# A change to a kernel

A Trainium2 kernel in raw Bass. Each change is traced through the code before it is run; then its result is given, and at the end why.

## The inputs

From the reference program:

~~~python
D_MODEL = 1024
BATCH = 1
SEQ = 256
DEPTH = 2
MEM_LEN = 256
HEAD_DIM = 128
A_HEADS = 8
B_HEADS = 8
A_WIDTH = A_HEADS * HEAD_DIM
B_WIDTH = B_HEADS * HEAD_DIM
EVEN_WIDTH = A_WIDTH + B_WIDTH
EVEN_IN = 3 * A_WIDTH + 3 * B_WIDTH + EVEN_WIDTH
C_WIDTH = D_MODEL
C_BLOCKS = 8
C_BLOCK_DIM = C_WIDTH // C_BLOCKS
CONV_WIDTH = 4
RG_C = 8.0
D_HEADS = 8
D_WIDTH = D_HEADS * HEAD_DIM
ODD_WIDTH = C_WIDTH + D_WIDTH
ODD_IN = C_WIDTH + 3 * D_WIDTH + ODD_WIDTH
HGRN_CHUNK = 32
RET_CHUNK = 64
MOBA_BLOCK = 256
MOBA_TOPK = 3
MOBA_QCHUNK = 16
ROPE_THETA = 500000.0
ROPE_DIM = HEAD_DIM // 4
RET_THETA = 10000.0
XA_HEADS = 4
XA_HEAD_DIM = 128
XA_WIDTH = XA_HEADS * XA_HEAD_DIM
N_EVEN = (DEPTH + 1) // 2
N_ODD = DEPTH // 2
EPS = 1e-6
kernel_name = 'hybrid_hgrn2_moba_rglru_retention'
~~~

The reference program's inputs, by name, type and shape:

~~~text
x: float32 [1, 256, 1024]
mem: float32 [1, 256, 1024]
positions: int32 [1, 256]
hgrn_lb_logits: float32 [3, 1024]
ev_norm: float32 [1, 1024]
ev_w_in: float32 [1, 1024, 8192]
ev_hgrn_gain: float32 [1, 1024]
ev_w_out: float32 [1, 2048, 1024]
od_norm: float32 [1, 1024]
od_w_in: float32 [1, 1024, 6144]
od_conv_w: float32 [1, 4, 1024]
od_conv_b: float32 [1, 1024]
od_rg_wa: float32 [1, 8, 128, 128]
od_rg_ba: float32 [1, 1024]
od_rg_wx: float32 [1, 8, 128, 128]
od_rg_bx: float32 [1, 1024]
od_rg_lambda: float32 [1, 1024]
od_ret_gain: float32 [1, 1024]
od_ret_bias: float32 [1, 1024]
od_w_out: float32 [1, 2048, 1024]
xa_norm: float32 [2, 1024]
xa_mem_norm: float32 [2, 1024]
xa_wq: float32 [2, 1024, 512]
xa_wkv: float32 [2, 1024, 1024]
xa_wo: float32 [2, 512, 1024]
final_norm: float32 [1024]
~~~

## The kernel

This version passes the check below. Parts that the changes do not touch are left out, as marked.

~~~python
from contextlib import ExitStack
import numpy as np
import concourse.bass as bass
from concourse import mybir
F32 = mybir.dt.float32
F32R = mybir.dt.float32r
I32 = mybir.dt.int32
ALU = mybir.AluOpType
ACT = mybir.ActivationFunctionType
AX_X = mybir.AxisListType.X
P = 128
S = 256
D = 1024
KC = D // P
T = S // P
# ... lines 16 to 36 left out
SLABS = []
for _g in range(2):
    SLABS += [("A", "f", "F", _g), ("A", "i", "T", _g), ("A", "q", "F", _g), ("A", "z", "F", _g)]
for _g in range(2):
# ... lines 41 to 43 left out
for _g in range(2):
    SLABS += [("C", "x", "F", _g), ("C", "z", "F", _g)]
for _g in range(2):
# ... lines 47 to 50 left out
def slab(stage, part, g=0):
    return [n for n, s in enumerate(SLABS) if s[0] == stage and s[1] == part and s[3] == g][0]
TURN = {}
_t = 0
for _n, (_stage, _part, _kind, _g) in enumerate(SLABS):
    if _stage[:3] == "OUT" and _part[0] == 1:
        TURN[_n] = TURN[_n - 2]
# ... lines 58 to 63 stand in the diff
            return ctx.enter_context(nc.sbuf_tensor(name, shape, dt))
        def sem(name):
            return ctx.enter_context(nc.semaphore(name))
# ... lines 67 to 69 left out
        xT_hi = sb("xT_hi", [P, KC, S], F32R)
        xT_lo = sb("xT_lo", [P, KC, S], F32R)
        y_hi = sb("y_hi", [P, 2 * KC, S], F32R)
        y_lo = sb("y_lo", [P, 2 * KC, S], F32R)
        x_sb = sb("x_residual", [P, T, D])
        memT = sb("memT", [P, KC, S])
        W = sb("work", [P, 6, 1024])
# ... lines 77 to 84 left out
        ident = sb("ident", [P, P])
# ... lines 86 to 99 left out
        st = sb("stats", [P, 64])
        def wview(i, n=1):
            return W[:, i:i + n, :].rearrange("p a b -> p (a b)")
        mem_rows = shared[:, :].rearrange("p (t d) -> p t d", t=T)
# ... lines 104 to 107 left out
        fgain = wview(1)
        kx = scan_mask[:, :].rearrange("p (h t) -> p h t", h=4)
        proj = [ctx.enter_context(nc.psum_tensor(f"proj{i}", [P, 512], F32)) for i in range(4)]
        head = [ctx.enter_context(nc.psum_tensor(f"head{i}", [P, 512], F32)) for i in range(4)]
        first_landed = [sem(f"first_landed{q}") for q in range(4)]
        w_landed = [sem(f"w_landed{i}") for i in range(2)]
# ... lines 114 to 122 stand in the diff
        pos_landed = sem("pos_landed")
        rg_landed = [sem(f"rg_landed{g}") for g in range(2)]
        fgain_landed = sem("fgain_landed")
        out_landed = sem("out_landed")
# ... lines 127 to 140 left out
        row_normed = sem("row_normed")
        sumsq = sem("sumsq")
        inv_ready = sem("inv_ready")
        rstd_ready = sem("rstd_ready")
        normed = sem("normed")
        turned = sem("turned")
        memT_ready = sem("memT_ready")
        xT_hi_ready = sem("xT_hi_ready")
        xT_lo_ready = sem("xT_lo_ready")
        mn_hi_ready = sem("mn_hi_ready")
        mn_lo_ready = sem("mn_lo_ready")
        x_added = sem("x_added")
# ... lines 153 to 156 left out
        y_hi_ready = sem("y_hi_ready")
        y_lo_ready = sem("y_lo_ready")
# ... lines 159 to 188 left out
        igate_ready = sem("igate_ready")
        decay_ready = sem("decay_ready")
# ... lines 191 to 198 left out
        last_root = sem("last_root")
# ... lines 200 to 205 stand in the diff
            return W[:, i, :].rearrange("p (h r c) -> p h r c", h=4, r=4)
# ... lines 207 to 209 left out
        def dram_slab(n):
            stage, part, kind, g = SLABS[n]
# ... lines 212 to 223 left out
            layer = int(stage[2])
# ... lines 225 to 230 left out
        def raw_quarter(n, q):
            kind = SLABS[n][2]
# ... lines 233 to 239 left out
        def ring_quarter(ring, n, q):
            return ring[:, q, :].rearrange("p (k c) -> p k c", k=KC if SLABS[n][2] == "F" else 2)
        def bank(n, u, half=0):
            return proj[2 * ((TURN[n] + half) % 2) + u]
        def free_of(n, u, half=0):
# ... lines 245 to 255 stand in the diff
            return blocks(2)
        block = ctx.enter_context(nc.Block())
        @block.sync
        def _(sp):
            for t in range(T):
                sp.dma_start(x_sb[:, t, :], I["x"][0][P * t:P * t + P, :]).then_inc(x_landed[t], 16)
            def first_quarter(q):
                sp.dma_start(raw_quarter(0, q), dram_slab(0)[:, :, P * q:P * q + P]).then_inc(first_landed[q], 16)
            for q in range(4):
                first_quarter(q)
            for n in range(1, NSLAB):
                if n == 2:
                    sp.dma_start(const[:], I["shape_constants"]).then_inc(pos_landed, 16)
                    sp.dma_start(memT[:, 0, :].bitcast(I32), I["positions"].broadcast_to([P, S])).then_inc(pos_landed, 16)
                if n >= 2:
                    sp.wait_ge(lo_ready, 4 * (n - 1))
                if n == slab("B", "z", 0):
                    sp.dma_start(mem_rows, I["mem"][0].rearrange("(t p) d -> p t d", p=P)).then_inc(mem_landed, 16)
                if n == slab("C", "x", 0):
                    for m, name in enumerate(("od_rg_wa", "od_rg_wx")):
                        for g in range(2):
                            sp.dma_start(rg_w[:, 2 * g + m], I[name][0][4 * g:4 * g + 4].rearrange(
                                "h i j -> i h j")).then_inc(rg_landed[g], 16)
                sp.dma_start(raw[:, n % 2, :].rearrange("p (k c) -> p k c", k=4 if SLABS[n][2] == "W" else KC),
                             dram_slab(n)).then_inc(w_landed[n % 2], 16)
# ... lines 281 to 292 stand in the diff
            pool.memset(ident[:], 0.0)
            pool.drain()
            pool.affine_select(out=ident[:], in_=ident[:], compare_op=ALU.not_equal, fill=1.0, base=0,
# ... lines 296 to 298 left out
            for name, rows in PARAM_ROWS[1:]:
                src = I[name]
                src = (src.rearrange("(k p) -> k p", p=P) if len(src.shape) == 1 else
# ... lines 302 to 305 left out
                pool.dma_start(prm_rows[r - P * t:r - P * t + rows, t, :], src).then_inc(prm_landed, 16)
            pool.wait_ge(hi_ready, 1)
            pool.tensor_tensor(ring_quarter(w_lo, 0, 0), raw_quarter(0, 0), ring_quarter(w_hi, 0, 0).bitcast(F32),
                               ALU.subtract).then_inc(first_lo, 1)
# ... lines 310 to 324 left out
                               pattern=[[1, S]], channel_multiplier=-1)
# ... lines 326 to 336 stand in the diff
                pool.tensor_tensor(half_decay[:, :, 0:4:3, :], f[:, :, 2:5:2, :], f[:, :, 3:6:2, :], ALU.mult)
# ... lines 338 to 344 left out
                                   f[:, :, 1:8:4, :].broadcast_to([P, 4, 2, 64]), ALU.mult)
# ... lines 346 to 368 stand in the diff
                n, q = divmod(4 * n + q + 3, 4)
                if n >= NSLAB:
                    return
                if n == 0:
                    act.wait_ge(first_landed[q], 16)
                elif q == 0:
                    act.wait_ge(w_landed[n % 2], 16 * ((n + 1) // 2))
                if n >= 1:
                    act.wait_ge(quarter_used, 4 * (n - 1) + q + 1)
                act.activation(ring_quarter(w_hi, n, q), raw_quarter(n, q), ACT.Copy).then_inc(hi_ready, 1)
            def square_half(i, src, c):
                if i > 1 and c == 0:
                    act.wait_ge(inv_ready, i - 1)
                for t in range(T):
                    act.drain()
                    last = act.activation(junk[:, 0:512], src[:, t, 512 * c:512 * c + 512], ACT.Square,
                                          accum_out=st[:, 2 * c + t:2 * c + t + 1])
                last.then_inc(sumsq, 1)
            def root(i):
                act.wait_ge(inv_ready, i)
# ... lines 389 to 397 stand in the diff
                    act.activation(y_hi[:, k, :], memT[:, k, :], ACT.Copy,
                                   scale=param("xa_mem_norm", KC * layer + k)).then_inc(mn_hi_ready, 1)
            def silu(n):
                i = {"A": 0, "B": 2, "C": 4, "D": 6}[SLABS[n][0]] + SLABS[n][3]
# ... lines 402 to 409 left out
            def copy_bank(n, u, dst, s):
                filled(act, n, u)
                act.activation(dst, bank(n, u)[:], ACT.Copy).then_inc(s, 1)
# ... lines 413 to 416 left out
            def y_high(i):
                G = i % 4
                act.wait_ge(y_ready, i + 1)
                act.activation(y_hi[:, 4 * G:4 * G + 4, :], y_src(i), ACT.Copy).then_inc(y_hi_ready, 1)
            def row_factor(t):
# ... lines 422 to 425 left out
                act.activation(st[:, 4 + t:5 + t], st[:, t:t + 1], ACT.Sqrt, scale=1.0 / D,
                               bias=st[:, 60:61]).then_inc(row_root, 1)
# ... lines 428 to 500 left out
            def softmax_exp(i, h, moba):
                act.wait_ge(row_max, i)
                for t in range(T):
# ... lines 504 to 508 left out
                    src = pr if moba else head[h][:, 256 * t:256 * t + 256]
                    act.activation(pr, src, ACT.Exp, bias=st[:, 24 + c:25 + c], scale=SCALE,
                                   accum_out=st[:, 32 + c:33 + c]).then_inc(probs, 1)
            def turn_rows_packed(n, u, w, s):
                filled(act, n, u)
                if w == 0 and u == 0:
                    act.wait_ge(k_ready, SLABS[n][3])
# ... lines 516 to 519 left out
            def stage_b(g):
# ... lines 521 to 535 left out
                else:
# ... lines 537 to 547 stand in the diff
                ahead(v, 0)
# ... lines 549 to 560 stand in the diff
                ahead(z, 1)
# ... lines 562 to 570 left out
            def cross_high(layer, u):
                act.wait_ge(o_psum, 8 + 2 * layer + (4 if layer else 0) + u + 1)
                act.activation(y_hi[:, KC + 2 * u:KC + 2 * u + 2, :], head[u][:].rearrange("p (h t) -> p h t", h=2),
                               ACT.Copy).then_inc(y_hi_ready, 1)
            def query(nq, h):
                act.wait_ge(quarter_used, 4 * nq + h + 1)
                act.activation(blocks(0)[:, h, :], bank(nq, h % 2, h // 2)[:, 0:S], ACT.Copy).then_inc(q_rows, 1)
                act.drain().then_inc(free_of(nq, h % 2, h // 2), 1)
            def first_cross():
                nk, nq, nv, no = (slab("XA0", c) for c in "kqvo")
# ... lines 581 to 609 left out
            def last_cross():
                nv, nq, no = (slab("XA1", c) for c in "vqo")
# ... lines 612 to 775 left out
            def stage_d(g):
# ... lines 777 to 825 left out
                for u in range(2):
                    act.wait_ge(o_psum, 10 + 2 * g + u + 1)
                    act.activation(W[:, 5, 512 * u:512 * u + 512], head[u][:], ACT.Square).then_inc(o_square, 1)
# ... lines 829 to 836 left out
            def last_square(t, c):
                act.wait_ge(x_added, 12 + 2 * t + c + 1)
                act.drain()
                act.activation(junk[:, 0:512], x_sb[:, t, 512 * c:512 * c + 512], ACT.Square,
                               accum_out=st[:, 2 * c + t:2 * c + t + 1]).then_inc(last_sumsq, 1)
            def root_of_tile(t):
                act.wait_ge(first_half_ms, t + 1)
                act.drain()
                act.activation(st[:, 6 + t:7 + t], st[:, 2 + t:3 + t], ACT.Sqrt, scale=1.0 / D,
                               bias=st[:, 4 + t:5 + t]).then_inc(last_root, 1)
            def scaled(t, c):
                act.wait_ge(last_rstd, t + 1)
                act.activation(x_sb[:, t, 512 * c:512 * c + 512], W[:, 2 + t, 512 * c:512 * c + 512], ACT.Copy,
                               scale=st[:, 8 + t:9 + t]).then_inc(fin_act, 1)
            last_square(0, 0)
# ... lines 852 to 862 stand in the diff
            def ahead(n, q):
                n, q = divmod(4 * n + q + 3, 4)
                if n >= NSLAB:
                    return
# ... lines 867 to 882 stand in the diff
                                                 st[:, 6 + t:7 + t], None, ALU.mult)
# ... lines 884 to 891 stand in the diff
                for k in ks:
                    dve.wait_ge(mn_hi_ready, KC * use + k + 1)
                    dve.scalar_tensor_tensor(out=y_lo[:, k, :], in0=memT[:, k, :],
                                             scalar=param("xa_mem_norm", KC * layer + k),
                                             in1=y_hi[:, k, :].bitcast(F32),
                                             op0=ALU.mult, op1=ALU.subtract).then_inc(mn_lo_ready, 1)
            def add_turn(n, c, half=0):
                for t in range(T):
                    filled(dve, n, t, half)
                    dve.tensor_tensor(x_sb[:, t, 512 * c:512 * c + 512], bank(n, t, half)[:],
                                      x_sb[:, t, 512 * c:512 * c + 512], ALU.add).then_inc(x_added, 1)
# ... lines 903 to 914 left out
            for t in range(T):
# ... lines 916 to 918 left out
                for c in range(2):
                    dve.tensor_scalar(mem_rows[:, t, 512 * c:512 * c + 512], x_sb[:, t, 512 * c:512 * c + 512],
                                      st[:, 6 + t:7 + t], None, ALU.mult).then_inc(row_normed, 1)
# ... lines 922 to 925 left out
            dve.tensor_tensor(ring_quarter(w_lo, 0, 1), raw_quarter(0, 1), ring_quarter(w_hi, 0, 1).bitcast(F32),
                              ALU.subtract).then_inc(lo_ready, 2)
# ... lines 928 to 1012 left out
            def gated_a(g):
# ... lines 1014 to 1020 left out
                dve.tensor_tensor(blocks(4), blocks(4), zs[:], ALU.mult).then_inc(y_ready, 1)
            def stage_a(g):
# ... lines 1023 to 1053 left out
                dve.tensor_tensor(wview(0), wview(1), wview(0), ALU.mult).then_inc(kinv_ready, 1)
                ahead(q, 0)
# ... lines 1056 to 1062 stand in the diff
                                      ALU.mult).then_inc(qdec_ready, 1)
                    if u == 0:
# ... lines 1065 to 1079 left out
                for h in range(4):
                    dve.wait_ge(att_psum, 4 * g + h + 1)
                    dve.copy_predicated(att[:, h, :], seen[:], head[h][:, 0:3 * P]).then_inc(att_ready, 1)
                ahead(z, 2)
                ahead(z, 3)
            def rope_moba(w, ready, done, cnt, n, q):
# ... lines 1086 to 1093 left out
                dve.drain()
                for h in range(4):
# ... lines 1096 to 1101 stand in the diff
                    for t in range(T):
                        c = 2 * h + t
# ... lines 1104 to 1131 left out
            def stage_b(g):
# ... lines 1133 to 1136 left out
                ahead(q, 3)
# ... lines 1138 to 1158 stand in the diff
                softmax_max(4 * g + 2, 1, True)
# ... lines 1160 to 1168 left out
            def cross_low(i, u):
                dve.wait_ge(y_hi_ready, i)
                dve.tensor_tensor(y_lo[:, KC + 2 * u:KC + 2 * u + 2, :], head[u][:].rearrange("p (h t) -> p h t", h=2),
                                  y_hi[:, KC + 2 * u:KC + 2 * u + 2, :].bitcast(F32), ALU.subtract
                                  ).then_inc(y_lo_ready, 1)
            def first_cross():
                nk, nq, nv, no = (slab("XA0", c) for c in "kqvo")
# ... lines 1176 to 1199 left out
            def last_cross():
                nv, nq, no = (slab("XA1", c) for c in "vqo")
# ... lines 1202 to 1222 left out
            def out_stage(name, layer, use):
# ... lines 1224 to 1226 left out
                if layer:
                    gated_d(1)
                ahead(n, 2)
# ... lines 1230 to 1237 stand in the diff
                mn_low(layer, use, range(4, 8))
# ... lines 1239 to 1263 left out
            def conv(g, u):
                cxp = wview(0, 2)[:, 0:4 * (S + 3)].rearrange("p (h t) -> p h t", h=4)
                xf = conv_out(g)
# ... lines 1267 to 1271 left out
                for j in range(1, 4):
                    dve.drain()
                    for h in (2 * u, 2 * u + 1):
                        last = dve.scalar_tensor_tensor(out=xf[:, h, :], in0=cxp[:, h, j:j + S],
# ... lines 1276 to 1283 stand in the diff
            def gated_c(g):
# ... lines 1285 to 1292 left out
            def stage_c(g):
                cx, z = slab("C", "x", g), slab("C", "z", g)
                if g == 0:
                    cxp = wview(0, 2)[:, 0:4 * (S + 3)].rearrange("p (h t) -> p h t", h=4)
                    dve.memset(cxp[:, :, 0:3], 0.0)
# ... lines 1298 to 1303 stand in the diff
                conv(g, 1)
# ... lines 1305 to 1311 left out
            def rope_full(n, u, w, done, i):
                dve.wait_ge(halves_swapped, i)
                src = bank(n, u)[:].rearrange("p (h t) -> p h t", h=2)
                dst = blocks(w)[:, 2 * u:2 * u + 2, :]
                tmp = rope_tmp[:, 2 * u:2 * u + 2, :]
                dve.tensor_tensor(dst, src, trig[:, 0:1, :].broadcast_to([P, 2, S]), ALU.mult)
                dve.tensor_tensor(tmp, tmp, trig[:, 1:2, :].broadcast_to([P, 2, S]), ALU.mult)
                dve.drain().then_inc(free_of(n, u), 1)
# ... lines 1320 to 1327 stand in the diff
                                             op0=ALU.mult, op1=ALU.mult)
# ... lines 1329 to 1335 left out
            def decayed(g, hs):
                for h in hs:
# ... lines 1338 to 1340 left out
                    dve.tensor_tensor(att[:, h, :], head[h][:, 0:384], dmask[:, h, :], ALU.mult).then_inc(att_ready, 1)
            def centred_rows(n, t):
                filled(dve, n, t)
                src = bank(n, t)[:].rearrange("p (h d) -> p h d", h=4)
# ... lines 1345 to 1350 left out
            def stage_d(g):
                q, k, v, z = (slab("D", c, g) for c in "qkvz")
# ... lines 1353 to 1375 stand in the diff
                decayed(g, (0, 1, 2, 3))
# ... lines 1377 to 1381 left out
            def add_last(t, c):
# ... lines 1383 to 1390 stand in the diff
                dve.tensor_scalar(st[:, 4 + t:5 + t], st[:, t:t + 1], 1.0 / D, EPS, ALU.mult, ALU.add
                                  ).then_inc(first_half_ms, 1)
            def factor(t):
                dve.wait_ge(last_root, t + 1)
                dve.reciprocal(st[:, 8 + t:9 + t], st[:, 6 + t:7 + t]).then_inc(last_rstd, 1)
            def scaled(t, c):
                dve.drain()
                dve.tensor_scalar(x_sb[:, t, 512 * c:512 * c + 512], W[:, 2 + t, 512 * c:512 * c + 512],
                                  st[:, 8 + t:9 + t], None, ALU.mult).then_inc(fin_ready, 1)
            stage_c(0)
            stage_c(1)
            stage_d(0)
# ... lines 1403 to 1416 stand in the diff
        @block.tensor
        def _(pe):
# ... lines 1419 to 1425 left out
            def quarter_f(n, q, x_hi=xT_hi, x_lo=xT_lo, norm=None, four_banks=False, ks=range(KC)):
# ... lines 1427 to 1435 left out
                dst = bank(n, u, half)[:, col:col + S]
                wh, wl = ring_quarter(w_hi, n, q), ring_quarter(w_lo, n, q)
                for k in ks:
                    if norm is not None:
                        pe.wait_ge(xT_lo_ready, KC * norm + k + 1)
# ... lines 1441 to 1445 left out
            def quarter_t(n, q, x_hi, x_lo, k0, half=0, start=True, stop=True):
                first = start and (q % 2 == 0 if SLABS[n][2] == "W" else q == 0)
                final = stop and (q % 2 == 1 if SLABS[n][2] == "W" else q == 3)
# ... lines 1449 to 1453 left out
                for t in range(T):
                    dst = bank(n, t, half)[:]
                    tok = slice(P * t, P * t + P)
                    for k in range(2):
# ... lines 1458 to 1463 stand in the diff
                if pair == 0:
# ... lines 1465 to 1467 left out
                dst = bank(n, t, half)[:]
# ... lines 1469 to 1476 left out
            def slab_f(n, qs=range(4), x=(xT_hi, xT_lo), norm=None):
                for q in qs:
                    quarter_f(n, q, x[0], x[1], norm=norm if q == 0 else None)
# ... lines 1480 to 1494 stand in the diff
            pe.wait_ge(masks_ready, 1)
            warm_up(6)
# ... lines 1497 to 1508 stand in the diff
                pe.wait_ge(hi_ready, 1)
                dst = bank(n, 0)[:, 0:S]
                wh, wl = ring_quarter(w_hi, n, 0), ring_quarter(w_lo, n, 0)
                for k in range(KC):
                    pe.wait_ge(xT_lo_ready, k + 1)
                    pe.matmul(dst, wh[:, k, :], xT_hi[:, k, :], start=(k == 0), stop=False)
                    pe.matmul(dst, wh[:, k, :], xT_lo[:, k, :], start=False, stop=False)
                pe.wait_ge(first_lo, 1)
                for k in range(KC):
# ... lines 1518 to 1524 stand in the diff
                pe.wait_ge(prm_landed, 16 * (len(PARAM_ROWS) - 1))
                pe.transpose(proj[2][:, 0:P], prm_rows[:, 0, :], ident[:])
                pe.transpose(proj[2][:, P:N_ROWS], prm_rows[0:N_ROWS - P, 1, :], ident[0:N_ROWS - P, 0:N_ROWS - P]
# ... lines 1528 to 1578 left out
            def values_out(h, spans):
                dst = head[h // 2][:, S * (h % 2):S * (h % 2) + S]
# ... lines 1581 to 1599 left out
            def stage_b(g):
# ... lines 1601 to 1607 left out
                else:
                    slab_f(q, [0, 1])
                    turn_probs_b(0)
                    slab_f(q, [2])
# ... lines 1612 to 1621 stand in the diff
                pe.wait_ge(q_ready, g + 1)
# ... lines 1623 to 1630 left out
            def out_proj(name, layer):
                n = slab(name, (0, 0))
                done = 4 if layer == 0 else 10
                pe.wait_ge(y_lo_ready, done - 2)
# ... lines 1635 to 1645 left out
                pe.wait_ge(y_lo_ready, done)
                slab_t(n + 2, x=(y_hi, y_lo), k0=KC, start=False)
                slab_t(n + 3, x=(y_hi, y_lo), k0=KC, start=False)
            def score(h, layer):
                pe.wait_ge(q_rows, 4 + 4 * layer + h + 1)
                if h == 0:
                    pe.wait_ge(k_rows, 6 + 2 * layer)
# ... lines 1653 to 1656 left out
            def turn_probs(h, layer):
                pe.wait_ge(probs_norm, 8 + 4 * layer + h + 1)
# ... lines 1659 to 1664 left out
            def values(h, layer):
                pe.wait_ge(probsT_ready, 8 + 4 * layer + h + 1)
# ... lines 1667 to 1669 left out
                    last.then_inc(o_psum, 1)
# ... lines 1671 to 1678 stand in the diff
                        score(q - 1, 0)
                slab_t(nv, [0], x=(y_hi, y_lo))
                score(3, 0)
                slab_t(nv, [1, 2], x=(y_hi, y_lo))
# ... lines 1683 to 1690 left out
                for q in range(4):
                    if q < 2:
                        pe.wait_ge(y_lo_ready, 5 + q)
                    quarter_t(no, q, y_hi, y_lo, KC + 2 * (q % 2), half=q // 2)
# ... lines 1695 to 1702 stand in the diff
                query(1)
# ... lines 1704 to 1720 left out
                pe.wait_ge(y_lo_ready, 11)
# ... lines 1722 to 1728 left out
                pe.wait_ge(y_lo_ready, 12)
# ... lines 1730 to 1735 left out
            stage_b(1)
# ... lines 1737 to 1744 stand in the diff
                    for h in range(4):
                        if m == 0 and h % 2 == 0:
                            pe.wait_ge(xf_ready, 2 * g + h // 2 + 1)
                        last = pe.matmul(head[2 * m + h // 2][:, S * (h % 2):S * (h % 2) + S], rg_w[:, 2 * g + m, h, :],
# ... lines 1749 to 1751 left out
            def stage_c(g):
# ... lines 1753 to 1755 left out
                if g:
                    pe.wait_ge(igate_ready, g)
# ... lines 1758 to 1763 left out
            def stage_d(g):
# ... lines 1765 to 1774 left out
                pe.wait_ge(igate_ready, 2)
# ... lines 1776 to 1824 left out
~~~

## The check

Each version is built for the chip and then run in the instruction-level simulator with its race detector on. The run must end, and the outputs must be finite and agree with the reference within bounds. A version can fail by a data race, a semaphore race, a deadlock, NaN or inf, wrong values, a read of memory that it has not written, or a refusal by the build. The simulator fills memory that was never written with NaN and refuses most reads of bytes that still belong to an earlier tile. The race detector takes semaphore waits and drains, with what follows from them, as order. Queue order serves between TensorE's matmuls and transposes, except in the row-tile case below; on another engine it does not order a compute instruction's write after an earlier compute instruction's read, whatever the distance. It also counts as data races, when nothing orders them, two engines on one PSUM bank and 32-partition quadrant, reads included; two matmuls from different row tiles of one tiling mode into one bank and quadrant; and two Pool instructions in which different Q7 cores both read or both write the same 16 partitions, the cores being counted from each operand's start partition. A wait on an engine's compute instruction covers its earlier compute instructions. Most reads of SBUF or PSUM bytes last written under another tensor's name are refused, padding included.

## Change 1, to the kernel above

~~~diff
--- before.py
+++ after.py
@@ -58,6 +58,8 @@
     else:
         TURN[_n] = _t
         _t += 2 if _kind == "W" or (_stage[:2] == "XA" and _part == "q") else 1
+ROW_SLABS = [n for n, (_stage, _part, _kind, _g) in enumerate(SLABS)
+             if _kind == "T" and not (_stage[:3] == "OUT" and _part[0] == 0)]
 def hybrid_trunk(nc, I, out):
     with ExitStack() as ctx:
         def sb(name, shape, dt=F32):
@@ -114,9 +116,9 @@
         hi_ready = sem("hi_ready")
         lo_ready = sem("lo_ready")
         quarter_used = sem("quarter_used")
+        first_tile_filled = sem("first_tile_filled")
         bank_free = [sem(f"bank_free{i}") for i in range(4)]
         x_landed = [sem(f"x_landed{t}") for t in range(T)]
-        a_squared = sem("a_squared")
         mem_landed = sem("mem_landed")
         gain_landed = sem("gain_landed")
         prm_landed = sem("prm_landed")
@@ -200,6 +202,8 @@
         last_rstd = sem("last_rstd")
         fin_ready = sem("fin_ready")
         fin_act = sem("fin_act")
+        fin_pool = sem("fin_pool")
+        first_tile_gained = sem("first_tile_gained")
         def blocks(i):
             return W[:, i, :].rearrange("p (h t) -> p h t", h=4)
         def pairs(i):
@@ -245,11 +249,16 @@
             return bank_free[2 * ((TURN[n] + half) % 2) + u]
         def filled(eng, n, u, half=0):
             kind = SLABS[n][2]
+            if kind == "T" and u == 0:
+                eng.wait_ge(first_tile_filled, ROW_SLABS.index(n) + 1)
+                return
             eng.wait_ge(quarter_used, 4 * n + (2 * u + 2 if kind == "F" else 2 * half + 2 if kind == "W" else 4))
         def y_src(i):
             if i == 5:
                 return late_row.rearrange("p (h t) -> p h t", h=4)
             return blocks((4, 4, 3, 3, 2, None, 2, 2)[i])
+        def turned_at(k):
+            return head[k % 4][:, S * (k // 4):S * (k // 4) + S]
         def conv_out(g):
             if g:
                 return v_sb[:, :, :].rearrange("p t c -> p (t c)").rearrange("p (h t) -> p h t", h=4)
@@ -281,12 +290,12 @@
             sp.wait_ge(turned, 4 * 5)
             sp.dma_start(fgain, I["final_norm"].rearrange("(a d) -> a d", a=1).broadcast_to([P, D])
                          ).then_inc(fgain_landed, 16)
-            sp.wait_ge(fin_act, 1)
-            sp.dma_start(out[0][0:P, 0:512], x_sb[:, 0, 0:512]).then_inc(out_landed, 16)
             sp.wait_ge(fin_ready, 1)
             sp.dma_start(out[0][0:P, 512:1024], x_sb[:, 0, 512:1024]).then_inc(out_landed, 16)
             sp.wait_ge(fin_ready, 2)
             sp.dma_start(out[0][P:S, 0:512], x_sb[:, 1, 0:512]).then_inc(out_landed, 16)
+            sp.wait_ge(fin_pool, 1)
+            sp.dma_start(out[0][0:P, 0:512], x_sb[:, 0, 0:512]).then_inc(out_landed, 16)
             sp.wait_ge(out_landed, 16 * 4)
         @block.gpsimd
         def _(pool):
@@ -326,11 +335,6 @@
             pool.affine_select(out=dist[:, S:3 * P], in_=dist[:, S:3 * P], compare_op=ALU.is_ge, fill=FAR, base=0,
                                pattern=[[1, P]], channel_multiplier=-1)
             pool.drain().then_inc(masks_ready, 1)
-            def y_low(i):
-                G = i % 4
-                pool.wait_ge(y_hi_ready, i + 1 + 2 * (i >= 4))
-                pool.tensor_tensor(y_lo[:, 4 * G:4 * G + 4, :], y_src(i), y_hi[:, 4 * G:4 * G + 4, :].bitcast(F32),
-                                   ALU.subtract).then_inc(y_lo_ready, 1)
             def keys_carried(g):
                 pool.wait_ge(exps_ready, 3 * g + 3)
                 f = chunk_decay
@@ -346,23 +350,18 @@
                 pool.tensor_tensor(pairs(2)[:, :, 0:2, :], pairs(0)[:, :, 0:2, :],
                                    half_decay[:, :, 0:2, :].broadcast_to([P, 4, 2, 64]), ALU.mult
                                    ).then_inc(k_carried, 1)
-            def rg_products(g):
-                pool.wait_ge(igate_ready, g + 1)
-                xf = conv_out(g)
-                pool.tensor_tensor(blocks(4), blocks(4), xf, ALU.mult)
-                pool.wait_ge(decay_ready, g + 1)
-                pool.drain()
-                pool.tensor_tensor(xf, blocks(5), blocks(5), ALU.mult).then_inc(a_squared, 1)
             keys_carried(0)
-            y_low(0)
             keys_carried(1)
-            for i in range(1, 4):
-                y_low(i)
-            rg_products(0)
-            y_low(4)
-            rg_products(1)
-            for i in range(5, 8):
-                y_low(i)
+            def first_tile_gain(c):
+                pool.wait_ge(x_added, 12 + c + 1)
+                pool.tensor_tensor(W[:, 2, 512 * c:512 * c + 512], x_sb[:, 0, 512 * c:512 * c + 512],
+                                   fgain[:, 512 * c:512 * c + 512], ALU.mult).then_inc(first_tile_gained, 1)
+            pool.wait_ge(fgain_landed, 16)
+            first_tile_gain(0)
+            first_tile_gain(1)
+            pool.wait_ge(last_rstd, 1)
+            pool.drain()
+            pool.tensor_scalar(x_sb[:, 0, 0:512], W[:, 2, 0:512], st[:, 8:9], None, ALU.mult).then_inc(fin_pool, 1)
         @block.scalar
         def _(act):
             def ahead(n, q):
@@ -389,9 +388,11 @@
                 act.activation(st[:, 6:8], st[:, 4:6], ACT.Sqrt).then_inc(rstd_ready, 1)
             def xT_high(i, j0, gain, gk):
                 for k in range(KC):
-                    if k % 2 == 0:
-                        act.wait_ge(turned, j0 + k // 2 + 1)
-                    act.activation(xT_hi[:, k, :], head[k // 2][:, S * (k % 2):S * (k % 2) + S], ACT.Copy,
+                    if k < 4:
+                        act.wait_ge(turned, j0 + k + 1)
+                    else:
+                        act.wait_ge(xT_lo_ready, KC * i + k - 3)
+                    act.activation(xT_hi[:, k, :], turned_at(k), ACT.Copy,
                                    scale=param(gain, gk + k)).then_inc(xT_hi_ready, 1)
             def mn_high(layer):
                 for k in range(KC):
@@ -537,11 +538,11 @@
                     act.wait_ge(mem_landed, 16)
                     square_half(1, mem_rows, 0)
                     square_half(1, mem_rows, 1)
+                    act.preload_act_table(ACT.Sqrt)
                 ahead(k, 2)
+                if g:
+                    root(1)
                 turn_rows_packed(k, 0, 1, k_rows)
-                if g:
-                    act.preload_act_table(ACT.Sqrt)
-                    root(1)
                 ahead(k, 3)
                 if g == 0:
                     y_high(1)
@@ -549,12 +550,12 @@
                 turn_rows_packed(k, 1, 1, k_rows)
                 ahead(v, 1)
                 ahead(v, 2)
+                ahead(v, 3)
                 if g:
                     for j in range(4):
                         act.wait_ge(turned, 4 + j + 1)
-                        act.activation(memT[:, 2 * j:2 * j + 2, :], head[j][:].rearrange("p (k t) -> p k t", k=2),
+                        act.activation(memT[:, j:KC:4, :], head[j][:].rearrange("p (k t) -> p k t", k=2),
                                        ACT.Copy).then_inc(memT_ready, 1)
-                ahead(v, 3)
                 ahead(z, 0)
                 v_rows(v)
                 softmax_exp(8 * g + 2, 0, True)
@@ -852,11 +853,10 @@
             last_square(0, 1)
             root_of_tile(0)
             last_square(1, 0)
-            scaled(0, 0)
             last_square(1, 1)
             root_of_tile(1)
             scaled(1, 1)
-            act.wait_ge(fin_act, 2)
+            act.wait_ge(fin_act, 1)
             act.dma_start(out[0][P:S, 512:1024], x_sb[:, 1, 512:1024]).then_inc(out_landed, 16)
         @block.vector
         def _(dve):
@@ -867,16 +867,20 @@
                 dve.wait_ge(hi_ready, 4 * n + q + 1)
                 dve.tensor_tensor(ring_quarter(w_lo, n, q), raw_quarter(n, q),
                                   ring_quarter(w_hi, n, q).bitcast(F32), ALU.subtract).then_inc(lo_ready, 1)
-            def rstd(i):
+            def rstd(i, wait=True):
                 dve.wait_ge(sumsq, 2 * (i + 1))
                 dve.tensor_tensor(st[:, 4:6], st[:, 0:2], st[:, 2:4], ALU.add)
                 dve.drain()
                 dve.tensor_scalar(st[:, 4:6], st[:, 4:6], 1.0 / D, EPS, ALU.mult, ALU.add)
                 dve.drain()
                 dve.reciprocal(st[:, 4:6], st[:, 4:6]).then_inc(inv_ready, 1)
-                dve.wait_ge(rstd_ready, i + 1)
-            def norm_rows(i, src, dst):
-                rstd(i - 1)
+                if wait:
+                    dve.wait_ge(rstd_ready, i + 1)
+            def norm_rows(i, src, dst, factor=True):
+                if factor:
+                    rstd(i - 1)
+                else:
+                    dve.wait_ge(rstd_ready, i)
                 for c in range(2):
                     for t in range(T):
                         last = dve.tensor_scalar(dst[:, t, 512 * c:512 * c + 512], src[:, t, 512 * c:512 * c + 512],
@@ -884,8 +888,8 @@
                     last.then_inc(normed, 1)
             def xT_low(i, gain, gk):
                 for k in range(KC):
-                    dve.wait_ge(xT_hi_ready, KC * i + k - k % 2 + 2)
-                    dve.scalar_tensor_tensor(out=xT_lo[:, k, :], in0=head[k // 2][:, S * (k % 2):S * (k % 2) + S],
+                    dve.wait_ge(xT_hi_ready, KC * i + k + 1)
+                    dve.scalar_tensor_tensor(out=xT_lo[:, k, :], in0=turned_at(k),
                                              scalar=param(gain, gk + k), in1=xT_hi[:, k, :].bitcast(F32),
                                              op0=ALU.mult, op1=ALU.subtract).then_inc(xT_lo_ready, 1)
             def mn_low(layer, use, ks):
@@ -1056,7 +1060,10 @@
                 ahead(q, 1)
                 ahead(q, 2)
                 if g:
-                    dve.wait_ge(y_lo_ready, g)
+                    dve.wait_ge(y_hi_ready, 1)
+                    dve.tensor_tensor(y_lo[:, 0:4, :], y_src(0), y_hi[:, 0:4, :].bitcast(F32), ALU.subtract
+                                      ).then_inc(y_lo_ready, 1)
+                    dve.drain()
                 for u in range(2):
                     filled(dve, q, u)
                     dve.tensor_tensor(W[:, 4, 512 * u:512 * u + 512], bank(q, u)[:], W[:, 3, 512 * u:512 * u + 512],
@@ -1096,6 +1103,11 @@
                     a = 32 * h
                     last = dve.tensor_tensor(blocks(w)[0:32, h, :], x[a:a + 32, :], y[a:a + 32, :], ALU.add)
                 last.then_inc(done, 1)
+            def y_low(i):
+                G = i % 4
+                dve.wait_ge(y_hi_ready, i + 1 + 2 * (i >= 4))
+                dve.tensor_tensor(y_lo[:, 4 * G:4 * G + 4, :], y_src(i), y_hi[:, 4 * G:4 * G + 4, :].bitcast(F32),
+                                  ALU.subtract).then_inc(y_lo_ready, 1)
             def softmax_max(i, h, moba):
                 dve.wait_ge(scores, i)
                 if moba:
@@ -1138,21 +1150,26 @@
                 if g:
                     gated_b(0)
                 ahead(k, 0)
+                if g:
+                    y_low(2)
                 ahead(k, 1)
                 if g == 0:
                     gated_a(1)
+                if g:
+                    rstd(0, wait=False)
                 ahead(k, 2)
                 if g:
-                    norm_rows(1, mem_rows, mem_rows)
+                    norm_rows(1, mem_rows, mem_rows, factor=False)
                 rope_moba(0, q_rows, q_ready, 2 * g + 2, k, 3)
                 ahead(v, 0)
                 rope_moba(1, k_rows, k_ready, 2 * g + 2, v, 1)
                 ahead(v, 2)
+                if g == 0:
+                    y_low(1)
                 ahead(v, 3)
                 ahead(z, 0)
                 if g == 0:
                     softplus()
-                dve.wait_ge(y_lo_ready, 2 + g)
                 if g == 0:
                     dve.wait_ge(masks_ready, 3)
                 softmax_max(4 * g + 1, 0, True)
@@ -1230,8 +1247,14 @@
                 ahead(n, 3)
                 if layer == 0:
                     gated_b(1)
-                for q in range(4):
-                    ahead(n + 1, q)
+                ahead(n + 1, 0)
+                if layer:
+                    y_low(7)
+                ahead(n + 1, 1)
+                if layer == 0:
+                    y_low(3)
+                ahead(n + 1, 2)
+                ahead(n + 1, 3)
                 ahead(n + 2, 0)
                 mn_low(layer, use, range(0, 4))
                 ahead(n + 2, 1)
@@ -1276,8 +1299,14 @@
                                                         scalar=param("od_conv_w", KC * j + 4 * g + h),
                                                         in1=xf[:, h, :], op0=ALU.mult, op1=ALU.add)
                 last.then_inc(xf_ready, 1)
+            def gated_input(g):
+                dve.wait_ge(igate_ready, g + 1)
+                dve.tensor_tensor(blocks(4), blocks(4), conv_out(g), ALU.mult)
             def one_minus_a2(g):
-                dve.wait_ge(a_squared, g + 1)
+                dve.wait_ge(decay_ready, g + 1)
+                dve.drain()
+                dve.tensor_tensor(conv_out(g), blocks(5), blocks(5), ALU.mult)
+                dve.drain()
                 dve.scalar_tensor_tensor(out=blocks(3), in0=conv_out(g), scalar=1.0, in1=blocks(3), op0=ALU.add,
                                          op1=ALU.mult).then_inc(one_minus, 1)
                 dve.memset(blocks(5)[:, :, 0:1], 0.0)
@@ -1298,6 +1327,8 @@
                 ahead(cx, 0)
                 ahead(cx, 1)
                 ahead(cx, 2)
+                if g:
+                    gated_input(0)
                 conv(g, 0)
                 ahead(cx, 3)
                 ahead(z, 0)
@@ -1320,8 +1351,6 @@
                 dve.tensor_tensor(dst, dst, tmp, ALU.add).then_inc(done, 1)
             def gated_d(g):
                 dve.wait_ge(o_rstd, 3 + g)
-                if g:
-                    dve.wait_ge(y_lo_ready, 9)
                 for h in range(4):
                     dve.scalar_tensor_tensor(out=blocks(2)[:, h, :], in0=head[h // 2][:, S * (h % 2):S * (h % 2) + S],
                                              scalar=param("od_ret_gain", 4 * g + h), in1=blocks(4)[:, h, :],
@@ -1353,23 +1382,29 @@
                 ahead(q, 0)
                 ahead(q, 1)
                 if g:
+                    y_low(5)
                     gated_d(0)
                 ahead(q, 2)
                 rope_full(q, 0, 0, q_ready, 4 * g + 1)
                 ahead(q, 3)
                 ahead(k, 0)
+                ahead(k, 1)
                 rope_full(q, 1, 0, q_ready, 4 * g + 2)
-                ahead(k, 1)
                 ahead(k, 2)
                 rope_full(k, 0, 1, k_ready, 4 * g + 3)
                 ahead(k, 3)
                 if g == 0:
+                    gated_input(1)
                     one_minus_a2(1)
+                else:
+                    y_low(6)
                 ahead(v, 0)
                 rope_full(k, 1, 1, k_ready, 4 * g + 4)
                 ahead(v, 1)
                 ahead(v, 2)
                 ahead(v, 3)
+                if g == 0:
+                    y_low(4)
                 centred_rows(v, 0)
                 centred_rows(v, 1)
                 ahead(z, 0)
@@ -1383,8 +1418,9 @@
                 dve.wait_ge(last_filled, 2 * t + c + 1)
                 dve.tensor_tensor(x_sb[:, t, 512 * c:512 * c + 512], bank(NSLAB - 1, t, c)[:],
                                   x_sb[:, t, 512 * c:512 * c + 512], ALU.add).then_inc(x_added, 1)
-                dve.drain()
-                dve.tensor_tensor(W[:, 2 + t, 512 * c:512 * c + 512], x_sb[:, t, 512 * c:512 * c + 512],
+            def last_gain(c):
+                dve.drain()
+                dve.tensor_tensor(W[:, 3, 512 * c:512 * c + 512], x_sb[:, 1, 512 * c:512 * c + 512],
                                   fgain[:, 512 * c:512 * c + 512], ALU.mult)
             def mean_of_first_half(t):
                 dve.wait_ge(last_sumsq, 2 * t + 1)
@@ -1403,14 +1439,17 @@
             stage_d(1)
             out_stage("OUT1", 1, 2)
             last_cross()
-            dve.wait_ge(fgain_landed, 16)
             add_last(0, 0)
             mean_of_first_half(0)
             add_last(0, 1)
             add_last(1, 0)
-            mean_of_first_half(1)
+            dve.wait_ge(fgain_landed, 16)
+            last_gain(0)
             factor(0)
             add_last(1, 1)
+            mean_of_first_half(1)
+            last_gain(1)
+            dve.wait_ge(first_tile_gained, 2)
             scaled(0, 1)
             factor(1)
             scaled(1, 0)
@@ -1458,6 +1497,8 @@
                         pe.matmul(dst, x_hi[:, k0 + k, tok], wh[:, k, :], start=first and k == 0, stop=False)
                         pe.matmul(dst, x_lo[:, k0 + k, tok], wh[:, k, :], start=False, stop=False)
                         last = pe.matmul(dst, x_hi[:, k0 + k, tok], wl[:, k, :], start=False, stop=final and k == 1)
+                    if t == 0 and final and SLABS[n][2] == "T":
+                        last.then_inc(first_tile_filled, 1)
                 last.then_inc(quarter_used, 1)
             def last_products(q, t):
                 n, pair, half = NSLAB - 1, q // 2, q % 2
@@ -1480,15 +1521,13 @@
             def slab_t(n, qs=range(4), x=(xT_hi, xT_lo), k0=0, start=True, stop=True):
                 for q in qs:
                     quarter_t(n, q, x[0], x[1], k0 + 2 * q, start=start, stop=stop)
-            def turn_rows(src, norm, ks=range(KC)):
-                for k in ks:
-                    if k % 4 == 0:
-                        pe.wait_ge(normed, 2 * norm + k // 4 - 1)
-                    for t in range(T):
-                        last = pe.transpose(head[k // 2][:, S * (k % 2) + P * t:S * (k % 2) + P * t + P],
-                                            src[:, t, P * k:P * k + P], ident[:])
-                    if k % 2:
-                        last.then_inc(turned, 1)
+            def turn_rows(src, norm):
+                pe.wait_ge(normed, 2 * norm)
+                for b in range(4):
+                    for k in (b, b + 4):
+                        for t in range(T):
+                            last = pe.transpose(turned_at(k)[:, P * t:P * t + P], src[:, t, P * k:P * k + P], ident[:])
+                    last.then_inc(turned, 1)
             def warm_up(n):
                 for _ in range(n):
                     pe.matmul(proj[3][:, 0:P], ident[:], ident[:], start=True, stop=True)
@@ -1497,12 +1536,12 @@
             pe.wait_ge(gain_landed, 16)
             pe.transpose(proj[2][:, 0:KC], prm_rows[0:KC, 0, :], ident[0:KC, 0:KC]).then_inc(prm_turned, 1)
             for t in range(T):
-                for k in range(KC):
-                    if k % 4 == 0:
-                        pe.wait_ge(row_normed, 2 * t + k // 4 + 1)
-                    last = pe.transpose(head[k // 2][:, S * (k % 2) + P * t:S * (k % 2) + P * t + P],
-                                        mem_rows[:, t, P * k:P * k + P], ident[:])
-                    if t and k % 2:
+                warm_up(3 if t else 5)
+                pe.wait_ge(row_normed, 2 * t + 2)
+                for b in range(4):
+                    for k in (b, b + 4):
+                        last = pe.transpose(turned_at(k)[:, P * t:P * t + P], mem_rows[:, t, P * k:P * k + P], ident[:])
+                    if t:
                         last.then_inc(turned, 1)
             def first_quarter_products(n):
                 take_bank(n, 0)
@@ -1518,7 +1557,6 @@
                     last = pe.matmul(dst, wl[:, k, :], xT_hi[:, k, :], start=False, stop=(k == KC - 1))
                 last.then_inc(quarter_used, 1)
             def first_slab(n):
-                warm_up(10)
                 first_quarter_products(n)
                 slab_f(n, [1])
                 pe.wait_ge(prm_ready, 1)
@@ -1612,10 +1650,10 @@
                     out_b(0)
                     slab_f(q, [3])
                     slab_f(k)
-                    slab_t(v, [0])
+                    slab_t(v, [0, 1])
                     pe.wait_ge(y_ready, 3)
                     turn_rows(mem_rows, 1)
-                    slab_t(v, [1, 2, 3])
+                    slab_t(v, [2, 3])
                 slab_f(z, [0])
                 if g:
                     pe.wait_ge(memT_ready, 4)
@@ -1671,8 +1709,9 @@
             def first_cross():
                 nk, nq, nv, no = (slab("XA0", c) for c in "kqvo")
                 pe.wait_ge(mn_lo_ready, KC)
-                slab_f(nk, x=(y_hi, y_lo))
+                slab_f(nk, [0, 1, 2], x=(y_hi, y_lo))
                 turn_rows(W[:, 0:2, :], 2)
+                slab_f(nk, [3], x=(y_hi, y_lo))
                 for q in range(4):
                     quarter_f(nq, q, norm=1 if q == 0 else None, four_banks=True)
                     if q >= 1:
@@ -1695,8 +1734,9 @@
             def last_cross():
                 nv, nq = (slab("XA1", c) for c in "vq")
                 pe.wait_ge(mn_lo_ready, KC * 3)
-                slab_t(nv, x=(y_hi, y_lo))
+                slab_t(nv, [0, 1, 2], x=(y_hi, y_lo))
                 turn_rows(W[:, 0:2, :], 4)
+                slab_t(nv, [3], x=(y_hi, y_lo))
                 def query(q, ks=range(KC)):
                     quarter_f(nq, q, norm=3 if q == 0 else None, four_banks=True, ks=ks)
                 query(0)
@@ -1737,8 +1777,9 @@
             out_proj("OUT0", 0)
             first_cross()
             pe.wait_ge(mn_lo_ready, 2 * KC)
-            slab_f(slab("XA1", "k"), x=(y_hi, y_lo))
+            slab_f(slab("XA1", "k"), [0, 1, 2], x=(y_hi, y_lo))
             turn_rows(W[:, 0:2, :], 3)
+            slab_f(slab("XA1", "k"), [3], x=(y_hi, y_lo))
             def gates(g):
                 pe.wait_ge(rg_landed[g], 32)
                 for m in range(2):
~~~

### Trace

**Step 1, the hunks in order.**
- `ROW_SLABS`: list of the T slabs whose bank is read out; `first_tile_filled` is new and `a_squared` goes.
- `fin_pool`, `first_tile_gained` are new.
- `filled` for T and u=0 waits on `first_tile_filled`; `turned_at(k)` maps k to `head[k%4]`, column `256*(k//4)`.
- SP: output DMA for tile 0, columns 0:512, moves behind `fin_pool`.
- Pool: `y_low` and `rg_products` go; a tail on W[:,2], fgain and x_sb tile 0 comes.
- ACT: `xT_high` waits, place of `root(1)`, memT copy layout, tail without `scaled(0, 0)`.
- DVE: `rstd(wait)`, `norm_rows(factor)`, `xT_low`, `y_low` in eight places, `gated_input`, `one_minus_a2`, `ahead(k,1)` earlier, tail.
- PE: `first_tile_filled` increments, bank-wise transposes, warm-ups, `turn_rows` before the last quarters.

**Step 2, first_tile_filled.** `if t == 0 and final and SLABS[n][2] == "T"` increments once per T slab, at q=3 with `stop`. OUT parts (0,c) are excluded from the list, and their closing products are parts (1,c), `start=False`. Whether the (0,c) calls pass `stop=False` stands in left-out lines; an accumulation over both parts needs it. All increments come from PE in slab order, so counts match list positions. The reader takes bank u=0 while PE writes u=1, another bank. No collision.

**Step 3, transposes.** Bank b receives k=b and b+4, for two tiles; `turned` rises once per bank. Start-up: four increments at t=1, then norms 1 to 4 give 16, so `sp.wait_ge(turned, 4 * 5)` still holds after the final turn. memT: `memT[:, j:KC:4, :]` is k=j, j+4, matching the two halves of `head[j]`.

**Step 4, can ACT and DVE meet in one head bank?** ACT at k=4 reads `head[0]` after `xT_lo_ready >= 8i+1`, which is DVE's k=0. At k=7 it waits 8i+4, DVE's k=3. DVE at k waits `xT_hi_ready >= 8i+k+1`. So the two are always on different banks: closed. Each wait points to a lower k, so the two loops cannot block each other once both run. That DVE reaches `xT_low` without needing a later ACT step rests on left-out lines for the cross stages.

**Step 5, turn before the last quarter.** `turn_rows(W[:, 0:2, :], 2)` sits before nk q=3. nk reads y_hi/y_lo, so the overwritten xT_hi is last read by earlier PE work, which `turned` covers. PE now waits for `normed` with q=3 outstanding. Would the norm need nk q=3? Its data come from the additions of the slab before; where ACT copies nk's second bank is in left-out lines. The printed lines show no cycle.

**Step 6, stage_b on g=1.** ACT: squares (`sumsq` 2), `ahead(k, 2)`, `root(1)` waiting `inv_ready` 1. DVE: `y_low(2)`, `ahead(k,1)`, `rstd(0, wait=False)`, then `ahead(k,2)`. DVE needs `y_hi_ready` 3 first. Is `y_high(2)` before `root(1)`? The original made DVE wait `y_lo_ready` 3 before `softmax_max`, which ACT's `softmax_exp` needs. Between `root(1)` and that exp the lines are printed and hold only `y_high(1)` for g=0. So `y_high(2)` is earlier: no cycle. PE turns mem_rows before v q=2; ACT's `ahead(v,3)` asks for v q=2 used, which needs no memT. Good.

**Step 7, y_low on DVE.** Counts: y_low(0..3) give 4, cross_low 5 and 6, y_low(4..7) give 10, cross_low 11 and 12. They match PE waits 2, 4, 5, 6, 8, 10, 11, 12.
y_low(0): wait `y_hi_ready` 1, subtract, `dve.drain()`, then W[:,4] is rewritten. Ordered.
y_low(1) reads W[:,4] in stage_b(0), and the wait `y_lo_ready, 2 + g` is gone. Does a DVE write to W[:,4] follow without a drain? `softplus()` and `softmax_max` stand between; their buffers and drains are left out. ACT writes come after `row_max`, covered by DVE. It stays a small open risk.
y_low(3): `ahead(n+1,1)` asks only for slab n+1 q=0, which needs `y_lo_ready` 2. y_low(7) likewise needs only slabs under wait 8. No cycle there.

**Step 8, gated_d without `y_lo_ready` 9.** gated_d(1) overwrites W[:,2], read by y_low(6) on the same engine. It waits `o_rstd` 4, which follows the group's output and so `att_ready` from `decayed(1)`, issued after y_low(6); a wait on that instruction covers earlier DVE ones. y_low(4) against gated_d(0) closes the same way through `decayed(0)`.

**Step 9, the RG-LRU products.** gated_input reads conv_out and writes W[:,4] after `igate_ready`. one_minus_a2 waits `decay_ready`, drains, writes conv_out, drains, reads it; the memset of `blocks(5)[:, :, 0:1]` follows the second drain. Read-before-write pairs are ordered.

**Step 10, Pool without y_low(0).** keys_carried(1) rewrites half_decay after `exps_ready` 6. The earlier detour through `y_hi_ready` 1 is lost. ACT must rewrite chunk_decay for g=1 after Pool's reads, so some wait on Pool's g=0 work precedes; that line is left out. gated_a(0) precedes `kinv_ready` 2 on DVE, since it must precede the printed y_low(0).

**Step 11, the tail.** x_added 13 and 14 release Pool's gains into W[:,2]; add_last waits on PE's last products, after all attention reads. `last_rstd` 1 follows `last_root` 1, itself behind an ACT drain after both tile-0 squares, so Pool's write of x_sb[:,0,0:512] is safe, with its own `pool.drain()` for the read. DVE `scaled(0,1)` waits `first_tile_gained` 2. ACT `scaled(1,1)` waits `last_rstd` 2, covering `last_gain(1)`. `mean_of_first_half(1)` needs square (1,0), x_added 15. `fin_act` reaches 1 and `out_landed` 64. Pool's are all SBUF operands, all from partition 0.

**Step 12, weighing.** No printed line gives a fault. Riskiest is Pool's in-place final write of x_sb[:,0,0:512], closed by `pool.wait_ge(last_rstd, 1)` and the drain. Residual doubt is a race at y_low(1) or keys_carried(1), or a hang in left-out ACT order. Forecast: it should pass.

Verdict before the run: it passes the check (chance of passing: 73 in 100).

### Result

The version passed the check. It also gave the right result on a Trainium2 chip.

## Why change 1 passed

A near version failed with a data race:

~~~text
PsumBankConflict: PSUM bank conflict (core 0): DVE READ(head0) and the earlier Activation READ(head0) both use PSUM bank 4, partitions 0-31, and nothing orders them: the earlier instruction is Activation instruction #9 and engine DVE is only synchronized with Activation instructions through #8.
Prior Instruction I-251 : ACT Activation out=[dt.float32r@xT_hi_set+256:[[2048, 128], [1, 256]]] in=[dt.float32@head0_set+256:[[512, 128], [1, 256]], 0, dt.float32@prm_set+1:[[160, 128], [1, 1]], 0] func=ActivationFunctionType.Copy  update:S[xT_hi_ready]++1
[cut]
~~~

From that version to this one (the hunks that bear on the fault; 2 others are left out):

~~~diff
--- before.py
+++ after.py
@@ -258,4 +258,6 @@
                 return late_row.rearrange("p (h t) -> p h t", h=4)
             return blocks((4, 4, 3, 3, 2, None, 2, 2)[i])
+        def turned_at(k):
+            return head[k % 4][:, S * (k // 4):S * (k // 4) + S]
         def conv_out(g):
             if g:
@@ -387,7 +389,9 @@
             def xT_high(i, j0, gain, gk):
                 for k in range(KC):
-                    if k % 2 == 0:
-                        act.wait_ge(turned, j0 + k // 2 + 1)
-                    act.activation(xT_hi[:, k, :], head[k // 2][:, S * (k % 2):S * (k % 2) + S], ACT.Copy,
+                    if k < 4:
+                        act.wait_ge(turned, j0 + k + 1)
+                    else:
+                        act.wait_ge(xT_lo_ready, KC * i + k - 3)
+                    act.activation(xT_hi[:, k, :], turned_at(k), ACT.Copy,
                                    scale=param(gain, gk + k)).then_inc(xT_hi_ready, 1)
             def mn_high(layer):
@@ -885,6 +889,6 @@
             def xT_low(i, gain, gk):
                 for k in range(KC):
-                    dve.wait_ge(xT_hi_ready, KC * i + k + 1 if i == 0 else KC * i + k - k % 2 + 2)
-                    dve.scalar_tensor_tensor(out=xT_lo[:, k, :], in0=head[k // 2][:, S * (k % 2):S * (k % 2) + S],
+                    dve.wait_ge(xT_hi_ready, KC * i + k + 1)
+                    dve.scalar_tensor_tensor(out=xT_lo[:, k, :], in0=turned_at(k),
                                              scalar=param(gain, gk + k), in1=xT_hi[:, k, :].bitcast(F32),
                                              op0=ALU.mult, op1=ALU.subtract).then_inc(xT_lo_ready, 1)
@@ -1535,12 +1537,10 @@
             pe.transpose(proj[2][:, 0:KC], prm_rows[0:KC, 0, :], ident[0:KC, 0:KC]).then_inc(prm_turned, 1)
             for t in range(T):
-                for k in range(KC):
-                    if k == 0:
-                        warm_up(3 if t else 5)
-                    if k % 4 == 0:
-                        pe.wait_ge(row_normed, 2 * t + k // 4 + 1)
-                    last = pe.transpose(head[k // 2][:, S * (k % 2) + P * t:S * (k % 2) + P * t + P],
-                                        mem_rows[:, t, P * k:P * k + P], ident[:])
-                    if t and k % 2:
+                warm_up(3 if t else 5)
+                pe.wait_ge(row_normed, 2 * t + 2)
+                for b in range(4):
+                    for k in (b, b + 4):
+                        last = pe.transpose(turned_at(k)[:, P * t:P * t + P], mem_rows[:, t, P * k:P * k + P], ident[:])
+                    if t:
                         last.then_inc(turned, 1)
             def first_quarter_products(n):
~~~

The place most easily broken is the hand-over of the turned rows, where ACT's `xT_high` and DVE's `xT_low` both read the `head` banks.

The deciding rule is in the message and the Trainium skill's PSUM page: two engines may not touch one bank and quadrant unordered, reads included.

The near version kept `head[k // 2]`, so k=0 and k=1 share head0, but for `i == 0` DVE waited only `KC * i + k + 1`. The printed Activation is k=1: it reads `head0_set+256`, writes `xT_hi_set+256`, and is #9, while DVE had waited through #8. The DVE read is k=0: its wait of 1 ends at #8, and the wait of 2 at k=1 would cover #9.

The kernel before change 1 was protected by `KC * i + k - k % 2 + 2`, which waits for both ACT reads of a bank.

Change 1 drops that wait, and `turned_at` with ACT's new `xT_lo_ready` wait protects instead: neighbouring k lie in different banks, and a bank holds k and k+4. ACT at k=4 waits `KC * i + k - 3`, that is 8i+1, DVE's k=0. DVE at k waits 8i+k+1, ACT's k. So the reads of a bank run ACT k, DVE k, ACT k+4, DVE k+4. The PE loops `for k in (b, b + 4)` fill the banks in that layout.

`turned_at` without the new `xT_lo_ready` wait: not run.

The trace in hindsight. The forecast was right. Step 4 decided it, pairing 8i+1 and 8i+4 with DVE's k=0 and k=3. One reason there is false: "Each wait points to a lower k". DVE's wait 8i+k+1 is met by ACT's same k; only ACT's wait points lower, to k-4. There is still no cycle.

Step 12 named Pool's last write as riskiest, yet the near run failed at the place step 4 covers. Its "in-place" is also wrong: that instruction reads `W[:, 2, 0:512]` and only writes `x_sb[:, 0, 0:512]`. Steps 2, 5, 7 and 10 rested partly on left-out lines: `stop` on OUT parts, the first cross's bank copies, what stands between `y_low(1)` and the next W[:,4] writer, and the order around `keys_carried(1)`. The pass settles these for the checker's run.

To carry over. When a wait covering all of one engine's reads of a PSUM bank is shortened to one read, list which indices share each bank and check that every pair of reads by ACT and DVE in it is ordered in one direction.
